# A change to a kernel

A Trainium2 kernel in raw Bass. Each change is traced through the code before it is run; then its result is given, and at the end why.

## The inputs

From the reference program:

~~~python
D_MODEL = 1024
BATCH = 1
SEQ = 1024
DEPTH = 1
N_MIXERS = 2
N_SB_LAYERS = (DEPTH + N_MIXERS - 1) // N_MIXERS
N_NSA_LAYERS = DEPTH // N_MIXERS
N_HEADS = 16
HEAD_DIM = 64
MIX_WIDTH = N_HEADS * HEAD_DIM
N_KV_HEADS = 4
GROUP = N_HEADS // N_KV_HEADS
SB_IN = 3 * MIX_WIDTH
NSA_IN = MIX_WIDTH + 6 * N_KV_HEADS * HEAD_DIM + 3 * N_HEADS
D_FF = ((8 * D_MODEL + 2) // 3 + 255) // 256 * 256
PLE_DIM = 256
Q_BLOCK = 128
REL_BUCKETS = 32
REL_MAX_DIST = 128
CMP_LEN = 32
CMP_STRIDE = 16
CMP_HIDDEN = 256
SEL_LEN = 64
SEL_TOPK = 16
WINDOW = 512
FORCED_SCORE = 100.0
EPS = 1e-6
_first_inputs = first_inputs
_narrow_inputs = first_inputs
EXPAND = 2
D_INNER = EXPAND * D_MODEL
D_CONV = D_INNER // 2
D_RET = D_INNER - D_CONV
RET_HEADS = 4
RET_QK_DIM = 256
RET_V_DIM = D_RET // RET_HEADS
CONV_WIDTH = 31
CHUNK = 128
ROPE_BASE = 10000.0
NORM_EPS = 1e-6
N_IN = 3 * D_CONV + 2 * RET_HEADS * RET_QK_DIM + 2 * D_RET
_first_inputs_2 = second_inputs
CHUNK_3 = 64
def setup_inputs(seed=0):
    out = dict(first_inputs(seed))
    for name, value in second_inputs(seed + 1).items():
        if name != "x":
            out[name + "_2"] = value
    for name, value in third_inputs(seed + 2).items():
        if name != "x":
            out[name + "_3"] = value
    return out
def setup_inputs(seed=0):
    import zlib
    import numpy as np
    out = dict(_drawn_inputs(seed))
    spreads = {}
    factors = {'conv_b_3': 2.71, 'ple_norm_w_3': 4.004}
    for name, (base, spread) in spreads.items():
        noise = np.random.default_rng([zlib.crc32(name.encode()), seed]).standard_normal(out[name].shape)
        drawn = base * np.exp(spread * noise) if base else spread * noise
        out[name] = __import__('jax').numpy.asarray(drawn.astype(out[name].dtype))
    for name, factor in factors.items():
        out[name] = (out[name] * factor).astype(out[name].dtype)
    return out
~~~

## The kernel

This version passes the check below. Parts that the changes do not touch are left out, as marked.

~~~python
from contextlib import ExitStack
import numpy as np
import concourse.bass as bass
from concourse import mybir
P = 128
D = 1024
KT = D // P
T = 1024
HALF = T // 2
F32 = mybir.dt.float32
F32R = mybir.dt.float32r
ACT = mybir.ActivationFunctionType
# ... lines 13 to 21 left out
RET_HEADS, RET_DIM = 4, 256
# ... lines 23 to 47 left out
for _name, _n, _dp, _du in PHASES:
# ... lines 49 to 68 left out
        for key in keys:
# ... lines 70 to 78 left out
        for key in keys:
# ... lines 80 to 84 left out
ATTN_UNIT, ATTN_PANEL, ATTN_FREED, ATTN_START, ATTN_FILLS, ATTN_END = attention_order()
# ... lines 86 to 94 left out
for _key in TURN_ORDER:
# ... lines 96 to 101 stand in the diff
PANEL_UNITS = {
# ... lines 103 to 111 left out
for _name in ("gate1", "s5_u", "xbc_first", "s5_z", "ssd_z", "xbc", "ssd_out", "gate3"):
    PANEL_UNITS[_name] = [2, 4]
COLS, _c = {}, 0
for _name, _n in [
    ("norm_mix", 8), ("norm_ffn", 8), ("norm_ple", 8), ("final_norm", 8),
    ("norm_g_2", 8), ("final_g_2", 8), ("norm_w_3", 8), ("ple_norm_w_3", 8), ("final_norm_w_3", 8),
    ("c_2", 8), ("ada_b_2", 24), ("conv_w_2", 8 * CONV_TAPS), ("conv_b_2", 8),
    ("conv_ln_g_2", 8), ("conv_ln_b_2", 8), ("ret_gn_g_2", 8), ("ret_gn_b_2", 8),
    ("conv_w_3", 16 * SSD_TAPS), ("conv_b_3", 16), ("s5_b_glu_3", 8), ("ssd_norm_w_3", 8),
# ... lines 121 to 126 left out
MOD_AFTER = {"ffn_first": {1: (0, 0), 2: (0, 1)}, "ffn": {1: (1, 0), 2: (1, 1), 7: (2, 0), 8: (2, 1)}}
# ... lines 128 to 138 stand in the diff
    def __add__(self, n):
# ... lines 140 to 147 left out
def units(name, i=None):
    return Count(i, UNITS[name], UNIT0[name])
def panels(name, i=None):
    return Count(i, PANELS[name], PANEL0[name])
def build(nc, ins, out, last=None):
# ... lines 153 to 157 left out
    with ctx:
        sems = {}
        def S(name):
            if name not in sems:
                sems[name] = ctx.enter_context(nc.semaphore(name))
            return sems[name]
        def sb(name, shape, dt=F32, stack=ctx):
            return stack.enter_context(nc.sbuf_tensor(name, shape, dt))
        def dram(name, shape):
            return nc.dram_tensor(name, shape, F32, kind="Internal").ap()
        banks = [ctx.enter_context(nc.psum_tensor(f"bank{b}", [P, 512], F32)) for b in range(8)]
# ... lines 169 to 176 left out
        mod = sb("mod", [P, 24])
        modg = sb("modg", [P, KT])
        eps = sb("eps", [P, 1])
# ... lines 180 to 182 left out
        dt = sb("dt", [P, CHUNKS, SSD_HEADS])
# ... lines 184 to 189 stand in the diff
        with ExitStack() as st:
            cf = sb("cf", [P, KT, 2], F32, st)
            ch = sb("ch", [P, KT, 2], F32R, st)
            cl = sb("cl", [P, KT, 2], F32R, st)
        dec = sb("dec", [P, 3, CHUNKS, SSD_HEADS])
        s5c = sb("s5c", [P, 12, S5_PAIRS])
        s5p = sb("s5p", [P, 2, S5_TAU + 1, S5_PAIRS])
        M = {name: mats[:, i, :] for i, name in enumerate(MATS)}
        def col(name, i, n=1):
            return cols[:, COLS[name][0] + i:COLS[name][0] + i + n]
        def norm_buffers(stack):
            return dict(sq=sb("sq", [P, 2, T], F32, stack), hn=sb("hn", [P, 4, HALF], F32, stack))
# ... lines 202 to 207 stand in the diff
            vtok = sb("vtok", [P, 2, CHUNKS, 2 * P], F32, st)
# ... lines 209 to 234 left out
        with ExitStack() as st:
# ... lines 236 to 238 left out
            gates = sb("gates", [P, 2, T], F32, st)
# ... lines 240 to 255 left out
        with ExitStack() as st:
# ... lines 257 to 259 left out
            cv = sb("cv", [P, KT, T], F32, st)
# ... lines 261 to 302 left out
        conv_spill = dram("conv_spill", [KT, P, T])
# ... lines 304 to 312 left out
        for th, i in ret_steps:
# ... lines 314 to 345 left out
        def ret_unit(kind, hd):
            return units("ret") + RET_UNIT[kind, hd]
# ... lines 348 to 449 left out
        def _(pe):
# ... lines 451 to 503 left out
            def s5_inputs(n):
# ... lines 505 to 508 left out
                for p in range(4):
                    for c in range(2):
                        for par in range(2):
                            rows = slice(par * S5_N, (par + 1) * S5_N)
                            mm = nc.tensor.matmul(banks[4 + c][rows, p * P:(p + 1) * P], w1[:, n % 2, c, p, rows],
                                                  u5[:, 8 * n + 2 * p + par, :], start=True, stop=True,
                                                  skip_group_check=True)
# ... lines 516 to 524 left out
            def s5_outputs(n):
# ... lines 526 to 530 left out
                for q in range(8):
                    rows = slice(q % 2 * S5_N, (q % 2 + 1) * S5_N)
                    for c in range(2):
                        mm = nc.tensor.matmul(banks[4 + q % 2][:, q // 2 * P + 1:(q // 2 + 1) * P],
                                              pb[rows, c, q // 2, :, :], s5[rows, c, 4 * n + q // 2, 0:S5_BLOCKS - 1],
# ... lines 536 to 548 stand in the diff
                    mm = nc.tensor.matmul(banks[bank + c // 4][:, c % 4 * P:(c % 4 + 1) * P],
                                          rv[:, row, c:c + 1].broadcast_to([P, P]), M["ident"], start=True, stop=True)
# ... lines 551 to 557 stand in the diff
                    norm_spread(name, 1, 2, "norm_spread")
            def out_two(unit, panel, high, low, norm=None, second=None):
# ... lines 560 to 791 left out
                        mm = nc.tensor.matmul(banks[2 + th][:, :], M["ones"], ot[:, m, th * HALF:(th + 1) * HALF],
                                              start=m == 0, stop=m == 1)
# ... lines 794 to 799 left out
                        mm = nc.tensor.matmul(banks[4][:, c:c + 1], qr[:, m, c * P:(c + 1) * P], M["ones"][:, 0:1],
                                              start=m == 0 and c == 0, stop=m == 1, skip_group_check=True)
# ... lines 802 to 831 left out
                    nc.tensor.matmul(banks[2 + th][:, :], M["ones"], acc[:, th * HALF:(th + 1) * HALF],
                                     start=True, stop=True).then_inc(S("mean_sum"), 1)
# ... lines 834 to 888 left out
                    nc.tensor.matmul(banks[seg_banks[q]][:, :], M["after"],
                                     mt[:, 4 * q:4 * q + 4, :].rearrange("p h t -> p (h t)"),
                                     start=True, stop=True).then_inc(S("seg_done"), 1)
# ... lines 892 to 917 left out
            def ssd_sums(c):
                pe.wait_ge(S("state_ready"), c + 2)
                pe.wait_ge(S("ssd_square"), c + 1)
                for g in range(SSD_GROUPS):
                    for m in range(2):
                        mm = nc.tensor.matmul(banks[7][:, g:g + 1], sq2[:, (2 * g + m) * P:(2 * g + m + 1) * P],
                                              M["ones"][:, 0:1], start=g == 0 and m == 0, stop=m == 1,
                                              skip_group_check=True)
# ... lines 926 to 963 left out
        def _(act):
            A = nc.scalar.activation
            def load_functions(table_set):
                act.add_instruction(mybir.InstLoadActFuncSet(
                    name=nc.get_next_instruction_name(), act_func_set_id=table_set, engine=act.engine,
                    ins=[], outs=[]))
# ... lines 970 to 991 stand in the diff
            def norm_high(name, i, mode="split"):
                th, k = i // KT, i % KT
                t, x = slice(th * HALF, (th + 1) * HALF), nb["hn"][:, i % 4, :]
                act.wait_ge(S("norm_scaled"), SPLIT0[name] + i + 1)
                if mode == "silu":
                    A(x, x, ACT.Silu, bias=col("conv_ln_b_2", k)).then_inc(S("norm_silu"), 1)
# ... lines 998 to 1003 left out
            def norm_highs(name, mode="split"):
                for i in range(2 * KT):
                    norm_high(name, i, mode)
            act.dma_start(cols[:, :], ins["cols"]).then_inc(S("setup"), 16)
            act.dma_start(mats[:, :, :], ins["mats"]).then_inc(S("setup"), 16)
# ... lines 1009 to 1020 stand in the diff
            act.wait_ge(S("c_ready"), 2)
# ... lines 1022 to 1033 stand in the diff
                    return
                if kind == "q":
                    if i >= 2:
                        act.wait_ge(S("scores_ready"), parts_before(8 * (i - 1)))
                    produced(act, a_unit(key))
                    A(qT[:, i % 2, u * HALF:(u + 1) * HALF], banks[u][:, :], ACT.Copy, scale=HEAD_DIM ** -0.5
                      ).then_inc(S(f"bank_free{u}"), 1)
                else:
                    if i >= 2:
                        act.wait_ge(S("value_done"), 16 * (i - 1))
                    produced(act, a_unit(key))
                    A(vtok[:, i % 2, 2 * u:2 * u + 2, :], banks[u % 2][:, :].rearrange("p (c n) -> p c n", n=2 * P),
                      ACT.Copy).then_inc(S(f"bank_free{u % 2}"), 1)
            def sigmoids(g, c):
# ... lines 1048 to 1051 left out
                for a in range(2):
                    n = parts_before(g, c) + a
                    if g >= 2:
                        act.wait_ge(S("at_full"), parts_before(g - 2, min(c, len(parts(g - 2)) - 1)) + a + 1)
# ... lines 1056 to 1059 left out
            def take_turned(g, c):
# ... lines 1061 to 1065 left out
                for a in range(2):
# ... lines 1067 to 1073 stand in the diff
            for g in range(STEPS):
# ... lines 1075 to 1090 left out
            if "ffn_first" in run:
# ... lines 1092 to 1107 left out
                def load_mod(n):
                    src = ins["mod_w"][n if isinstance(n, int) else bass.ds(n, 1)]
                    if not isinstance(n, int):
                        src = src.rearrange("o p x -> (o p) x")
                    act.dma_start(rawm[:, :, :].rearrange("p k n -> p (k n)"), src).then_inc(S("mod_in"), 16)
                act.wait_ge(S("norm_low"), SPLIT0["ffn"] + 2 * KT)
# ... lines 1114 to 1125 left out
            def side_take(name, norm):
                for m in range(2 * KT):
# ... lines 1128 to 1131 left out
                    if m >= 4:
# ... lines 1133 to 1148 stand in the diff
                    for th in range(2):
                        evicted(act, units("ffn_last") + (2 * k + th))
                    norm_square("ple", k)
# ... lines 1152 to 1158 stand in the diff
                act.wait_ge(S("conv_done"), CONV_DONE[n])
                act.dma_start(conv_spill[n], cout[:, n % 2, :] if n < KT - 1 else last_acc[:, :]
                              ).then_inc(S(f"conv_stored{n % 2}"), 16)
            def convolution(n):
# ... lines 1163 to 1170 left out
                if n == 1:
                    act.wait_ge(S("norm_low"), SPLIT0["first_final"] + 2 * KT)
                    act.dma_start(tabs[:, :, :], ins["rope"][0]).then_inc(S("tabs_in"), 16)
# ... lines 1174 to 1194 left out
            def retention(n):
# ... lines 1196 to 1216 left out
                for m in range(2):
                    A(qr[:, m, :], ot[:, m, :], ACT.Square).then_inc(S("o_square"), 1)
# ... lines 1219 to 1222 left out
                A(rv[:, 0, :], banks[4][:, 0:CHUNKS], ACT.Sqrt, bias=eps[:, 0:1], scale=1.0 / RET_DIM
                  ).then_inc(S("r_root"), 1)
# ... lines 1225 to 1230 stand in the diff
                        act.wait_ge(S("ry_done"), n * 4 + (2 * th + m + 1))
                        A(rh[:, m, t], ot[:, m, t], ACT.Copy).then_inc(S("rh_ready"), 1)
                    if n + 1 < RET_HEADS:
# ... lines 1234 to 1239 stand in the diff
                conv_store(KT - 2)
                for n in range(RET_HEADS):
# ... lines 1242 to 1251 stand in the diff
                act.wait_ge(S("norm_low"), SPLIT0["conv_ln"] + 2 * KT)
# ... lines 1253 to 1266 left out
                last = turn_unit("pw", "out", 3)
# ... lines 1268 to 1274 stand in the diff
                    n = i
                    unit = units(name, None if isinstance(i, int) else i)
# ... lines 1277 to 1443 left out
            if "glu" in run:
# ... lines 1445 to 1484 left out
                act.dma_start(pf[:, :, :], ins["p3"]).then_inc(S("side_in"), 16)
                side_high(2)
                last = turn_unit("glu", "out", 3)
                for k in range(KT):
                    for th in range(2):
                        evicted(act, last + (2 * k + th))
                    norm_square("ple3", k)
# ... lines 1492 to 1498 stand in the diff
        @block.vector
        def _(dve):
            V = nc.vector
            steps_done = 0
            def link(ins):
                nonlocal steps_done
# ... lines 1505 to 1514 stand in the diff
                link(V.tensor_tensor(rv[:, 2, :], rv[:, 1, :], rv[:, 1, :], ALU.mult))
                V.tensor_tensor(rv[:, 2, :], rv[:, 2, :], banks[4][:, KT:KT + CHUNKS], ALU.mult
                                ).then_inc(S("norm_second"), 1)
                dve.wait_ge(S("norm_root"), n + 2)
                link(V.reciprocal(rv[:, 4, :], rv[:, 3, :]))
                V.tensor_tensor(rv[:, 5, :], rv[:, 4, :], rv[:, 1, :], ALU.mult).then_inc(S("norm_inv"), 1)
            def norm_split(name, gain, mode="split", src=h):
                hn, n0 = nb["hn"], SPLIT0[name]
                spread = 2 * INV0[name]
                def scale(i):
# ... lines 1525 to 1527 left out
                    if i >= 4:
                        dve.wait_ge(S("norm_low"), n0 + i - 3)
                    V.scalar_tensor_tensor(hn[:, i % 4, :], src[:, k, th * HALF:(th + 1) * HALF], gain(k),
                                           banks[2 + th][:, :], ALU.mult, ALU.mult).then_inc(S("norm_scaled"), 1)
                def low(i):
# ... lines 1533 to 1540 left out
                    mm.then_inc(S("norm_low"), 1)
# ... lines 1542 to 1554 left out
            def gain(name):
                return lambda k: col(name, k)
            def side_low(n):
# ... lines 1558 to 1564 stand in the diff
                    for th in range(2):
                        t = slice(th * HALF, (th + 1) * HALF)
                        produced(dve, unit + (2 * n + th))
                        if gates is None:
                            V.tensor_tensor(h[:, n, t], banks[th][:, :], h[:, n, t], ALU.add
                                            ).then_inc(S(f"bank_free{th}"), 1)
# ... lines 1571 to 1577 stand in the diff
            def complex_product(link, out, x, y, tmp, conj=False, last=None):
# ... lines 1579 to 1583 left out
                if conj:
                    V.scalar_tensor_tensor(out[1], tmp[0], -1.0, tmp[1], ALU.mult, ALU.subtract).then_inc(last, 1)
                else:
                    link(TT(out[1], tmp[0], tmp[1], ALU.add))
            def s5_coefficients():
                k = [s5c[:, j, :] for j in range(12)]
                dve.wait_ge(S("s5_act"), 1)
                link(TT(k[4], k[0], k[3], ALU.mult))
                link(TT(k[6], k[1], k[3], ALU.mult))
                link(V.tensor_scalar(k[9], k[6], 1.0 / TURN, ROUND, ALU.mult, ALU.add))
                link(V.tensor_scalar(k[9], k[9], ROUND, None, ALU.subtract))
                for part in TURN_PARTS:
                    link(V.scalar_tensor_tensor(k[6], k[9], -part, k[6], ALU.mult, ALU.add))
                link(V.tensor_scalar(k[6], k[6], float(np.float32(np.pi)), -float(np.float32(np.pi)),
                                     ALU.min, ALU.max))
                V.tensor_copy(k[10], k[6]).then_inc(S("s5_angles"), 1)
                dve.wait_ge(S("s5_act"), 4)
                link(TT(k[8], k[8], k[8], ALU.mult))
                link(V.tensor_scalar(k[8], k[8], -2.0, 1.0, ALU.mult, ALU.add))
                pr, pi = s5p[:, 0], s5p[:, 1]
                link(V.memset(pr[:, 0, :], 1.0))
                link(V.memset(pi[:, 0, :], 0.0))
                link(TT(pr[:, 1, :], k[5], k[8], ALU.mult))
                link(TT(pi[:, 1, :], k[5], k[7], ALU.mult))
                for j in range(2, S5_TAU + 1):
                    complex_product(link, (pr[:, j, :], pi[:, j, :]), (pr[:, j - 1, :], pi[:, j - 1, :]),
                                    (pr[:, 1, :], pi[:, 1, :]), (k[9], k[10]))
                link(TT(k[9], k[0], k[0], ALU.mult))
                link(TT(k[10], k[1], k[1], ALU.mult))
                link(TT(k[9], k[9], k[10], ALU.add))
                link(V.reciprocal(k[11], k[9]))
                link(V.tensor_scalar(k[3], pr[:, 1, :], -1.0, None, ALU.add))
                link(TT(k[4], k[3], k[0], ALU.mult))
                link(TT(k[5], pi[:, 1, :], k[1], ALU.mult))
                link(TT(k[4], k[4], k[5], ALU.add))
                link(TT(k[5], pi[:, 1, :], k[0], ALU.mult))
                link(TT(k[6], k[3], k[1], ALU.mult))
# ... lines 1621 to 1631 stand in the diff
                    if i >= 2:
                        dve.wait_ge(S("scores_ready"), parts_before(8 * (i - 1)))
                    produced(dve, a_unit(key))
                    V.tensor_copy(kT[:, i % 2, u * HALF:(u + 1) * HALF], banks[u][:, :]
                                  ).then_inc(S(f"bank_free{u}"), 1)
                elif kind in ("out", "half"):
                    n, t = u // 2, slice(u % 2 * HALF, (u % 2 + 1) * HALF)
                    produced(dve, a_unit(key))
                    V.tensor_tensor(h[:, n, t], banks[u % 2][:, :], h[:, n, t], ALU.add
                                    ).then_inc(S(f"bank_free{u % 2}"), 1)
            def weights(g):
# ... lines 1643 to 1649 left out
                for a in range(2):
# ... lines 1651 to 1657 stand in the diff
                j, half = g // 8, g % 8 // 4
                weights(g + 1)
                for key in ATTN_FILLS[g, 0] + ATTN_FILLS[g, 1]:
                    attn_take(key)
                if g % 4 == 3:
                    dve.wait_ge(S("oh_ready"), g // 4 + 1)
                    V.tensor_tensor(ol[:, j % 2, half * HALF:(half + 1) * HALF], banks[5][:, :],
                                    oh[:, j % 2, half * HALF:(half + 1) * HALF].bitcast(F32), ALU.subtract
# ... lines 1666 to 1671 stand in the diff
# ... lines 1672 to 1682 left out
                def hidden_low(gh_before, parity, m):
                    for th in range(2):
                        dve.wait_ge(S("gh_ready"), gh_before + (2 * m + th + 1))
                        V.tensor_tensor(gl[:, parity, m, th * HALF:(th + 1) * HALF], gt[:, th, :],
                                        gh[:, parity, m, th * HALF:(th + 1) * HALF].bitcast(F32),
                                        ALU.subtract).then_inc(S("gl_ready"), 1)
                def modulation(n):
# ... lines 1690 to 1699 left out
                    V.tensor_reduce(m_, mdiag[:, :, :], mybir.AxisListType.X, ALU.add).then_inc(S("mod_step"), 1)
                    dve.wait_ge(S("mod_step"), n * 3 + 2)
                    V.tensor_tensor(m_, m_, b_, ALU.add).then_inc(S("mod_step"), 1)
# ... lines 1703 to 1707 left out
                with dve.Fori(0, TURNS["ffn"]) as i:
# ... lines 1709 to 1715 left out
# ... lines 1716 to 1723 stand in the diff
                    V.tensor_tensor(sg[:, m % 2, :], sg[:, m % 2, :], side[:, m // 2, t], ALU.mult
                                    ).then_inc(S("gated"), 1)
# ... lines 1726 to 1736 stand in the diff
                                       ).then_inc(S("gg_ready"), 1)
                dve.wait_ge(S("gg_ready"), 1)
                V.tensor_tensor(gg[:, :], modg[:, :], col("final_norm", 0, 8), ALU.mult).then_inc(S("gg_ready"), 1)
# ... lines 1740 to 1743 left out
                dve.wait_ge(S("norm_low"), SPLIT0["first_final"] + 2 * KT)
# ... lines 1745 to 1758 left out
            def conv_tap(n, k, acc, out):
                for th in range(2):
# ... lines 1761 to 1763 left out
                    if k == 0:
# ... lines 1765 to 1767 left out
                        V.tensor_scalar(o, a_in, w, col("conv_b_2", n), ALU.mult, ALU.add).then_inc(S("conv_step"), 1)
                        continue
                    dve.wait_ge(S("conv_step"), n * CONV_STEPS + (2 * k - 1 + th))
                    if k < CONV_TAPS - 1:
                        V.scalar_tensor_tensor(o, a_in, w, o, ALU.mult, ALU.add).then_inc(S("conv_step"), 1)
                    else:
                        if 2 <= n < KT - 1:
                            dve.wait_ge(S(f"conv_stored{n % 2}"), n // 2 * 16)
                        V.scalar_tensor_tensor(out(th), a_in, w, o, ALU.mult, ALU.add).then_inc(S("conv_done"), 1)
# ... lines 1777 to 1782 left out
            if "conv" in run:
                for n in range(KT - 1):
                    conv_input(n)
                    for k in range(CONV_TAPS):
# ... lines 1787 to 1792 stand in the diff
                    u0 = ret_unit("qk", n) + 4 * x
# ... lines 1794 to 1837 left out
                for th in range(2):
# ... lines 1839 to 1842 left out
                    for m in range(2):
                        dve.wait_ge(S("r_scaled"), n * 4 + (2 * th + m + 1))
                        V.scalar_tensor_tensor(ot[:, m, t], ot[:, m, t], col("ret_gn_b_2", 2 * n + m), rg[:, m, t],
                                               ALU.add, ALU.mult).then_inc(S("ry_done"), 1)
                for th in range(2):
                    t = slice(th * HALF, (th + 1) * HALF)
                    for m in range(2):
# ... lines 1850 to 1879 stand in the diff
                        for th in range(2):
                            t = slice(th * HALF, (th + 1) * HALF)
# ... lines 1882 to 2137 left out
            if "glu" in run:
                dve.wait_ge(S("h_back"), 16)
                for k in range(KT):
                    for th in range(2):
                        t = slice(th * HALF, (th + 1) * HALF)
                        produced(dve, units("ssd_out") + (2 * k + th))
                        TT(h[:, k, t], banks[th][:, :], h[:, k, t], ALU.add).then_inc(S(f"bank_free{th}"), 1)
                    dve.wait_ge(S("yg_high"), k + 1)
                    TT(y5l[:, k, :], yg[:, k % 2, :], y5h[:, k, :].bitcast(F32), ALU.subtract
                       ).then_inc(S("yg_low"), 1)
# ... lines 2148 to 2154 stand in the diff
                        for th in range(2):
# ... lines 2156 to 2168 left out
                               ).then_inc(S("vl_ready"), 1)
# ... lines 2170 to 2176 stand in the diff
# ... lines 2177 to 2180 left out
def lay_out(a):
    def tiles(w):
# ... lines 2183 to 2201 left out
    for key in sorted(ATTN_PANEL, key=lambda key: ATTN_PANEL[key]):
# ... lines 2203 to 2217 left out
    for kind, hd in RET_ORDER:
        parts = {"qk": (3, 4), "v": (5,), "out": ()}[kind]
# ... lines 2220 to 2246 left out
        elif name in ("dt_bias_3", "A_log_3", "ssd_D_3"):
# ... lines 2248 to 2293 left out
~~~

## The check

Each version is built for the chip and then run in the instruction-level simulator with its race detector on. The run must end, and the outputs must be finite and agree with the reference within bounds. A version can fail by a data race, a semaphore race, a deadlock, NaN or inf, wrong values, a read of memory that it has not written, or a refusal by the build. The simulator fills memory that was never written with NaN and refuses most reads of bytes that still belong to an earlier tile.

## Change 1, to the kernel above

~~~diff
--- before.py
+++ after.py
@@ -96,6 +96,7 @@
     _u = sum({"in": 4, "out": 16}[k] for k, _ in TURN_UNIT)
     TURN_UNIT[_key], TURN_PANEL[_key] = _u, len(TURN_FREED)
     TURN_FREED += [_u + n for n in {"in": [2, 4], "out": [8, 16]}[_key[0]]]
+CONV_LOADS = [2, 4, 0, 6]
 CONV_DONE = [2 * (n + 1) for n in range(KT)]
 S5_OUT_AFTER = {n + 7: n for n in range(8)}
 S5_ADD_AFTER = {e + 1: n for e, n in S5_OUT_AFTER.items()}
@@ -128,11 +129,17 @@
 MATS = ["ones", "ident", "after", "upto", "masked"]
 NORMS = [("mix", 1), ("ffn", 1), ("ple", 1), ("first_final", 2), ("conv_ln", 1), ("second_final", 2), ("ple3", 1),
          ("last_final", 1)]
-SQUARES_OF = dict(NORMS)
-SQUARES0, ROOT0, INV0, SPLIT0 = {}, {}, {}, {}
+NORMS_OF = dict(NORMS)
+ADDED_TILES = {"mix": 8, "conv_ln": 6, "ffn": 6, "ple": 6, "first_final": 6, "second_final": 4, "ple3": 6, "last_final": 6}
+SUMS_OF = {_name: KT - ADDED_TILES.get(_name, 1) + 1 for _name, _ in NORMS}
+SQUARES0, SUMMED0, ADDED0, ROOT0, INV0, SPLIT0 = {}, {}, {}, {}, {}, {}
 for _i, (_name, _n) in enumerate(NORMS):
-    SQUARES0[_name] = KT * sum(n for _, n in NORMS[:_i])
+    SQUARES0[_name] = KT * _i
+    SUMMED0[_name] = sum(SUMS_OF[m] for m, _ in NORMS[:_i])
+    ADDED0[_name] = sum(ADDED_TILES[m] * n - 1 for m, n in NORMS[:_i] if m in ADDED_TILES)
     ROOT0[_name], INV0[_name], SPLIT0[_name] = sum(n for _, n in NORMS[:_i]), _i, 2 * KT * _i
+def squares_added(name, k):
+    return ADDED0[name] + (2 * k + 1 if NORMS_OF[name] == 2 else k)
 class Count:
     def __init__(self, i, c, b):
         self.i, self.c, self.b = i, c, b
@@ -184,6 +191,7 @@
         da = sb("da", [P, CHUNKS, SSD_HEADS])
         with ExitStack() as st:
             rv = sb("rv", [P, 6, CHUNKS], F32, st)
+            gs = sb("gs", [P, 2, 2, KT], F32, st)
             gg = sb("gg", [P, KT], F32, st)
         dtmp = sb("dtmp", [P, CHUNKS, SSD_HEADS])
         expA = sb("expA", [P, SSD_HEADS])
@@ -202,6 +210,8 @@
         with ExitStack() as st:
             nb = norm_buffers(st)
         acc = nb["hn"][:, 0:2, :].rearrange("p a t -> p (a t)")
+        acc2 = nb["hn"][:, 2:4, :].rearrange("p a t -> p (a t)")
+        second_no = {"first_final": 0, "second_final": 1}
         with ExitStack() as st:
             qT = sb("qT", [P, 2, T], F32, st)
             kT = sb("kT", [P, 2, T], F32, st)
@@ -536,13 +546,25 @@
                                               start=c == 0, stop=c == 1, skip_group_check=True)
                 mm.then_inc(S("s5_carried"), 1)
             def norm_sum(name, k):
-                for j in range(SQUARES_OF[name]):
-                    n = SQUARES_OF[name] * k + j
-                    pe.wait_ge(S("norm_square"), SQUARES0[name] + n + 1)
+                last_added = ADDED_TILES.get(name, 1) - 1
+                if k < last_added:
+                    return
+                n = NORMS_OF[name]
+                ones = M["ones"][:, 0:1]
+                if k == last_added > 0:
+                    pe.wait_ge(S("norm_added"), squares_added(name, k))
+                    parts = [(acc, ones, slice(0, KT)), (acc2, ones, slice(KT, 2 * KT))][:n]
+                else:
+                    pe.wait_ge(S("norm_square"), SQUARES0[name] + k + 1)
+                    weights = ones if n == 1 else gs[:, second_no[name], :, k]
+                    parts = [(nb["sq"][:, k % 2, :], weights, slice(0, n * KT))]
+                for a, (x, weights, to) in enumerate(parts):
+                    sums = banks[4][:, to].rearrange("p (n c) -> p n c", c=KT)
                     for c in range(CHUNKS):
-                        mm = nc.tensor.matmul(banks[4][:, KT * j + c:KT * j + c + 1], nb["sq"][:, n % 2, c * P:(c + 1) * P],
-                                              M["ones"][:, 0:1], start=k == 0 and c == 0 and j == 0, stop=k == KT - 1, skip_group_check=True)
-                    mm.then_inc(S("norm_summed"), 1)
+                        mm = nc.tensor.matmul(sums[:, :, c], x[:, c * P:(c + 1) * P], weights,
+                                              start=k == last_added and c == 0 and a == 0, stop=k == KT - 1,
+                                              skip_group_check=True)
+                mm.then_inc(S("norm_summed"), 1)
             def norm_spread(name, row, bank, sem):
                 pe.wait_ge(S("norm_inv"), INV0[name] + 1)
                 for c in range(CHUNKS):
@@ -551,7 +573,7 @@
                     if c % 4 == 3:
                         mm.then_inc(S(sem), 1)
             def norm_end(name):
-                if SQUARES_OF[name] == 2:
+                if NORMS_OF[name] == 2:
                     norm_spread(name, 5, 2, "norm_spread")
                     norm_spread(name, 1, 5, "keep_spread")
                 else:
@@ -970,22 +992,23 @@
             def side_high(n):
                 act.wait_ge(S("side_in"), 16 * n)
                 A(ph[:, :, :], pf[:, :, :], ACT.Copy).then_inc(S("ph_ready"), 1)
-            def norm_square(name, k, src=h, gain=None):
-                for j in range(SQUARES_OF[name]):
-                    n = SQUARES_OF[name] * k + j
-                    if n >= 2:
-                        act.wait_ge(S("norm_summed"), SQUARES0[name] + n - 1)
-                    if j == 0:
-                        i = A(nb["sq"][:, n % 2, :], src[:, k, :], ACT.Square)
-                    else:
-                        i = A(nb["sq"][:, n % 2, :], src[:, k, :], ACT.Square, scale=gain(k))
-                    i.then_inc(S("norm_square"), 1)
+            def norm_square(name, k, src=h):
+                if k == 0 and name in ADDED_TILES:
+                    act.wait_ge(S("norm_low"), SPLIT0[name])
+                    A(acc[:, :], src[:, k, :], ACT.Square).then_inc(S("norm_square"), 1)
+                    return
+                added = ADDED_TILES.get(name, 0)
+                if k >= 2 and 1 <= k - 2 < added:
+                    act.wait_ge(S("norm_added"), squares_added(name, k - 2))
+                elif k >= 2:
+                    act.wait_ge(S("norm_summed"), SUMMED0[name] + max(k - 1 - max(added - 1, 0), 0))
+                A(nb["sq"][:, k % 2, :], src[:, k, :], ACT.Square).then_inc(S("norm_square"), 1)
             def norm_root(name):
                 A(rv[:, 4, 0:1], eps[:, 0:1], ACT.Sqrt)
-                act.wait_ge(S("norm_summed"), SQUARES0[name] + KT * SQUARES_OF[name])
+                act.wait_ge(S("norm_summed"), SUMMED0[name] + SUMS_OF[name])
                 A(rv[:, 0, :], banks[4][:, 0:CHUNKS], ACT.Sqrt, bias=eps[:, 0:1], scale=1.0 / D
                   ).then_inc(S("norm_root"), 1)
-                if SQUARES_OF[name] == 2:
+                if NORMS_OF[name] == 2:
                     act.wait_ge(S("norm_second"), sum(n == 2 and ROOT0[m] <= ROOT0[name] for m, n in NORMS))
                     A(rv[:, 3, :], rv[:, 2, :], ACT.Sqrt, bias=eps[:, 0:1], scale=1.0 / D
                       ).then_inc(S("norm_root"), 1)
@@ -1009,12 +1032,6 @@
             for k in range(0, KT, 2):
                 act.dma_start(h[:, k:k + 2, :], ins["x"][:, k:k + 2, :]).then_inc(S(f"x_in{k // 2}"), 16)
             act.dma_start(s5c[:, 0:3, :], ins["s5_small"]).then_inc(S("s5_small_in"), 16)
-            act.wait_ge(S("eps"), 1)
-            for k in range(KT):
-                act.wait_ge(S(f"x_in{k // 2}"), 16)
-                norm_square("mix", k)
-            norm_root("mix")
-            norm_highs("mix")
             act.wait_ge(S("setup"), 32)
             for m in range(2):
                 A(cf[:, :, m], col("c_2", 0, KT), ACT.Silu).then_inc(S("c_ready"), 1)
@@ -1022,12 +1039,12 @@
             A(ch[:, :, :], cf[:, :, :], ACT.Copy).then_inc(S("c_ready"), 1)
             A(identr[:, :], M["ident"], ACT.Copy)
             A(maskr[:, :], M["masked"], ACT.Copy).then_inc(S("maskr_ready"), 1)
-            act.wait_ge(S("s5_small_in"), 16)
-            A(s5c[:, 3, :], s5c[:, 2, :], ACT.Exp).then_inc(S("s5_act"), 1)
-            act.wait_ge(S("s5_angles"), 1)
-            A(s5c[:, 5, :], s5c[:, 4, :], ACT.Exp).then_inc(S("s5_act"), 1)
-            A(s5c[:, 7, :], s5c[:, 6, :], ACT.Sin).then_inc(S("s5_act"), 1)
-            A(s5c[:, 8, :], s5c[:, 6, :], ACT.Sin, scale=0.5).then_inc(S("s5_act"), 1)
+            act.wait_ge(S("eps"), 1)
+            for k in range(KT):
+                act.wait_ge(S(f"x_in{k // 2}"), 16)
+                norm_square("mix", k)
+            norm_root("mix")
+            norm_highs("mix")
             def attn_take(key):
                 kind, i, u = key
                 if kind not in ("q", "v"):
@@ -1067,7 +1084,15 @@
                     n = parts_before(g, c) + a
                     act.wait_ge(S("at_full"), n + 1)
                     A(at_[:, a, c * HALF:c * HALF + w], banks[6 + n % 2][:, :w], ACT.Copy).then_inc(S("at_ready"), 1)
-            for key in ATTN_START:
+            for key in ATTN_START[:2]:
+                attn_take(key)
+            act.wait_ge(S("s5_small_in"), 16)
+            A(s5c[:, 3, :], s5c[:, 2, :], ACT.Exp).then_inc(S("s5_act"), 1)
+            act.wait_ge(S("s5_angles"), 1)
+            A(s5c[:, 5, :], s5c[:, 4, :], ACT.Exp).then_inc(S("s5_act"), 1)
+            A(s5c[:, 7, :], s5c[:, 6, :], ACT.Sin).then_inc(S("s5_act"), 1)
+            A(s5c[:, 8, :], s5c[:, 6, :], ACT.Sin, scale=0.5).then_inc(S("s5_act"), 1)
+            for key in ATTN_START[2:]:
                 attn_take(key)
             for g in range(2):
                 sigmoids(g, 0)
@@ -1133,16 +1158,16 @@
                         norm_high(norm, m - 4)
                 for i in range(2 * KT - 4, 2 * KT):
                     norm_high(norm, i)
-            def gate_take(name, g, norm, gain):
+            def gate_take(name, g, norm):
                 for m in range(2 * KT):
                     produced(act, units(name) + m)
                     if m >= 2:
                         act.wait_ge(S("h_added"), 16 * g + m - 1)
                     A(sg[:, m % 2, :], banks[m % 2][:, :], ACT.Sigmoid).then_inc(S(f"bank_free{m % 2}"), 1)
                     if m % 2 and m >= 3:
-                        norm_square(norm, m // 2 - 1, gain=gain)
+                        norm_square(norm, m // 2 - 1)
                 act.wait_ge(S("h_added"), 16 * g + 16)
-                norm_square(norm, KT - 1, gain=gain)
+                norm_square(norm, KT - 1)
                 norm_root(norm)
             if "side1" in run:
                 for k in range(KT):
@@ -1152,7 +1177,7 @@
                 norm_root("ple")
                 side_take("side1", "ple")
             if "gate1" in run:
-                gate_take("gate1", 0, "first_final", lambda k: col("final_norm", k))
+                gate_take("gate1", 0, "first_final")
             if "conv" in run:
                 norm_highs("first_final", "mod")
             def conv_store(n):
@@ -1225,6 +1250,11 @@
                 if n == 0:
                     act.wait_ge(S("conv_stored0"), KT // 2 * 16)
                     act.wait_ge(S("conv_stored1"), (KT // 2 - 1) * 16)
+                if n == RET_HEADS - 1:
+                    act.wait_ge(S("conv_stored1"), KT // 2 * 16)
+                    for k in CONV_LOADS[:3]:
+                        act.dma_start(cv[:, k:k + 2, :], conv_spill[k:k + 2].rearrange("k p t -> p k t")
+                                      ).then_inc(S("cv_in"), 16)
                 for th in range(2):
                     t = slice(th * HALF, (th + 1) * HALF)
                     for m in range(2):
@@ -1234,6 +1264,11 @@
                         ret_v(n + 1, 1, th)
                 if n + 1 < RET_HEADS:
                     act.dma_start(tabs[:, :, :], ins["rope"][n + 1]).then_inc(S("tabs_in"), 16)
+                else:
+                    act.wait_ge(S("rl_ready"), n * 2 + 2)
+                    k = CONV_LOADS[3]
+                    act.dma_start(cv[:, k:k + 2, :], conv_spill[k:k + 2].rearrange("k p t -> p k t")
+                                  ).then_inc(S("cv_in"), 16)
             if "ret" in run:
                 for half in range(2):
                     ret_v(0, half)
@@ -1242,10 +1277,8 @@
                     retention(n)
             if "pw" in run:
                 all_evicted(act, "ret")
-                act.wait_ge(S("conv_stored1"), KT // 2 * 16)
-                act.dma_start(cv[:, :, :], conv_spill.rearrange("k p t -> p k t")).then_inc(S("cv_in"), 16)
-                act.wait_ge(S("ln_centered"), 2 * KT)
                 for k in range(KT):
+                    act.wait_ge(S("ln_centered"), 2 * k + 2)
                     norm_square("conv_ln", k, cv)
                 norm_root("conv_ln")
                 norm_highs("conv_ln", "silu")
@@ -1268,7 +1301,7 @@
                 for k in range(KT):
                     for th in range(2):
                         evicted(act, last + (2 * k + th))
-                    norm_square("second_final", k, gain=lambda k: col("final_g_2", k))
+                    norm_square("second_final", k)
                 norm_root("second_final")
             def spill_tiles(name, first, func, permuted=False):
                 for i in turns(act, 4):
@@ -1492,7 +1525,7 @@
                 norm_root("ple3")
                 side_take("side3", "ple3")
             if "gate3" in run:
-                gate_take("gate3", 1, "last_final", None)
+                gate_take("gate3", 1, "last_final")
             for k in range(KT):
                 act.wait_ge(S("h_final"), 2 * k + 2)
                 act.dma_start(out[:, k, :], h[:, k, :]).then_inc(S("stored"), 16)
@@ -1505,10 +1538,26 @@
                 steps_done += 1
                 ins.then_inc(S("vector_step"), 1)
                 dve.wait_ge(S("vector_step"), steps_done)
+            def norm_add(name, k):
+                if k >= ADDED_TILES[name]:
+                    return
+                dve.wait_ge(S("norm_square"), SQUARES0[name] + k + 1)
+                if k:
+                    dve.wait_ge(S("norm_added"), squares_added(name, k - 1))
+                    V.tensor_tensor(acc[:, :], acc[:, :], nb["sq"][:, k % 2, :], ALU.add
+                                    ).then_inc(S("norm_added"), 1)
+                if NORMS_OF[name] == 2:
+                    weight = gs[:, second_no[name], 1, k:k + 1]
+                    if k:
+                        mm = V.scalar_tensor_tensor(acc2[:, :], nb["sq"][:, k % 2, :], weight, acc2[:, :], ALU.mult,
+                                                    ALU.add)
+                    else:
+                        mm = V.tensor_scalar(acc2[:, :], acc[:, :], weight, None, ALU.mult)
+                    mm.then_inc(S("norm_added"), 1)
             def norm_inverse(name):
                 n = ROOT0[name]
                 dve.wait_ge(S("norm_root"), n + 1)
-                if SQUARES_OF[name] == 1:
+                if NORMS_OF[name] == 1:
                     V.reciprocal(rv[:, 1, :], rv[:, 0, :]).then_inc(S("norm_inv"), 1)
                     return
                 link(V.reciprocal(rv[:, 1, :], rv[:, 0, :]))
@@ -1558,7 +1607,7 @@
                 dve.wait_ge(S("ph_ready"), n)
                 V.tensor_tensor(pl[:, :, :], pf[:, :, :], ph[:, :, :].bitcast(F32), ALU.subtract
                                 ).then_inc(S("pl_ready"), 1)
-            def add_tiles(unit, gates=None, half_way=None):
+            def add_tiles(unit, gates=None, half_way=None, norm=None, then=None):
                 for n in range(KT):
                     if n == KT // 2 and half_way is not None:
                         half_way()
@@ -1571,7 +1620,19 @@
                         else:
                             V.scalar_tensor_tensor(h[:, n, t], banks[th][:, :], gates(n), h[:, n, t],
                                                    ALU.mult, ALU.add).then_inc(S(f"bank_free{th}"), 1)
+                    if norm is not None and n:
+                        norm_add(norm, n - 1)
+                    if then is not None:
+                        then(n)
             dve.wait_ge(S("setup"), 32)
+            link(V.memset(gs[:, :, 0, :], 1.0))
+            for n, name in enumerate(["final_norm", "final_g_2"]):
+                link(V.tensor_tensor(gs[:, n, 1, :], col(name, 0, KT), col(name, 0, KT), ALU.mult))
+            dve.wait_ge(S("c_ready"), 3)
+            V.tensor_tensor(cl[:, :, :], cf[:, :, :], ch[:, :, :].bitcast(F32), ALU.subtract
+                            ).then_inc(S("cl_ready"), 1)
+            for k in range(KT):
+                norm_add("mix", k)
             norm_inverse("mix")
             norm_split("mix", gain("norm_mix"))
             TT = V.tensor_tensor
@@ -1621,11 +1682,6 @@
                 link(TT(k[5], k[5], k[6], ALU.subtract))
                 link(TT(k[0], k[4], k[11], ALU.mult))
                 link(TT(k[1], k[5], k[11], ALU.mult))
-            dve.wait_ge(S("s5_small_in"), 16)
-            s5_coefficients()
-            dve.wait_ge(S("c_ready"), 3)
-            V.tensor_tensor(cl[:, :, :], cf[:, :, :], ch[:, :, :].bitcast(F32), ALU.subtract
-                            ).then_inc(S("cl_ready"), 1)
             def attn_take(key):
                 kind, i, u = key
                 if kind == "k":
@@ -1651,7 +1707,11 @@
                     dve.wait_ge(S("scanned"), 2 * g + a + 1)
                     V.tensor_tensor(ab[:, g % 2, a, 0:w - 1], ab[:, g % 2, a, 0:w - 1], fb[:, g % 2, a, 1:w], ALU.mult
                                     ).then_inc(S("a_ready"), 1)
-            for key in ATTN_START:
+            for key in ATTN_START[:4]:
+                attn_take(key)
+            dve.wait_ge(S("s5_small_in"), 16)
+            s5_coefficients()
+            for key in ATTN_START[4:]:
                 attn_take(key)
             weights(0)
             for g in range(STEPS):
@@ -1666,6 +1726,8 @@
                                     ).then_inc(S("ol_ready"), 1)
             for key in ATTN_END:
                 attn_take(key)
+                if key[2] % 2 and key[2] >= 3:
+                    norm_add("ffn", key[2] // 2 - 1)
             if "ffn_first" in run:
                 norm_inverse("ffn")
                 norm_split("ffn", gain("norm_ffn"))
@@ -1716,8 +1778,8 @@
                     add_tiles(unit + 32)
                     hidden_low(i * 8 + 8, 0, 1)
                 modulation(MOD_BATCHES - 1)
-                add_tiles(units("ffn_last"))
-            def gate_add(name, g):
+                add_tiles(units("ffn_last"), norm="ple")
+            def gate_add(name, g, norm):
                 for m in range(2 * KT):
                     t = slice(m % 2 * HALF, (m % 2 + 1) * HALF)
                     evicted(dve, units(name) + m)
@@ -1726,11 +1788,13 @@
                     dve.wait_ge(S("gated"), 16 * g + m + 1)
                     V.tensor_tensor(h[:, m // 2, t], h[:, m // 2, t], sg[:, m % 2, :], ALU.add
                                     ).then_inc(S("h_added"), 1)
+                    if m % 2 and m >= 3:
+                        norm_add(norm, m // 2 - 1)
             if "side1" in run:
                 norm_inverse("ple")
                 norm_split("ple", gain("norm_ple"))
             if "gate1" in run:
-                gate_add("gate1", 0)
+                gate_add("gate1", 0, "first_final")
             if "conv" in run:
                 dve.wait_ge(S("mod_step"), 3 * MOD_BATCHES)
                 V.scalar_tensor_tensor(modg[:, :], mod[:, 8:16], 1.0, col("norm_g_2", 0, 8), ALU.add, ALU.mult
@@ -1787,6 +1851,17 @@
                         conv_tap(n, k, lambda th: banks[2 + th][:, :],
                                  lambda th: cout[:, n % 2, th * HALF:(th + 1) * HALF])
                 conv_input(KT - 1)
+            def conv_total(n):
+                tiles = [k + m for k in CONV_LOADS for m in range(2)]
+                if n + 1 == KT:
+                    return
+                dve.wait_ge(S("cv_in"), 16 * ((n + 1) // 2 + 1))
+                if n == 0:
+                    V.tensor_tensor(acc[:, :], cv[:, tiles[0], :], cv[:, tiles[1], :], ALU.add
+                                    ).then_inc(S("mean_acc"), 2)
+                    return
+                dve.wait_ge(S("mean_acc"), n + 1)
+                V.tensor_tensor(acc[:, :], acc[:, :], cv[:, tiles[n + 1], :], ALU.add).then_inc(S("mean_acc"), 1)
             def retention(n):
                 dve.wait_ge(S("tabs_in"), n * 16 + 16)
                 for x, dst in enumerate((qr, kr)):
@@ -1850,30 +1925,27 @@
                         dve.wait_ge(S("rh_ready"), n * 4 + (2 * th + m + 1))
                         mm = V.tensor_tensor(rl[:, m, t], ot[:, m, t], rh[:, m, t].bitcast(F32), ALU.subtract)
                     mm.then_inc(S("rl_ready"), 1)
-                add_tiles(ret_unit("out", n), lambda n: mod[:, 16 + n:17 + n])
+                add_tiles(ret_unit("out", n), lambda n: mod[:, 16 + n:17 + n], then=conv_total if n == RET_HEADS - 1 else None)
             if "ret" in run:
                 for n in range(RET_HEADS):
                     retention(n)
             if "pw" in run:
-                dve.wait_ge(S("cv_in"), 16)
-                V.tensor_tensor(acc[:, :], cv[:, 0, :], cv[:, 1, :], ALU.add).then_inc(S("mean_acc"), 2)
-                for k in range(2, KT):
-                    dve.wait_ge(S("mean_acc"), k)
-                    V.tensor_tensor(acc[:, :], acc[:, :], cv[:, k, :], ALU.add
-                                    ).then_inc(S("mean_acc"), 1)
-                for th in range(2):
-                    dve.wait_ge(S("mean_sum"), th + 1)
-                    for k in range(KT):
+                for k in range(KT):
+                    for th in range(2):
+                        if k == 0:
+                            dve.wait_ge(S("mean_sum"), th + 1)
                         c_ = cv[:, k, th * HALF:(th + 1) * HALF]
                         V.scalar_tensor_tensor(c_, banks[2 + th][:, :], -1.0 / D, c_, ALU.mult, ALU.add
                                                ).then_inc(S("ln_centered"), 1)
+                    if k:
+                        norm_add("conv_ln", k - 1)
                 dve.wait_ge(S("ln_centered"), 2 * KT)
                 norm_inverse("conv_ln")
                 norm_split("conv_ln", gain("conv_ln_g_2"), "silu", cv)
                 for kind, i in TURN_ORDER:
                     unit = turn_unit("pw", kind, i)
                     if kind == "out":
-                        add_tiles(unit, lambda n: mod[:, 16 + n:17 + n])
+                        add_tiles(unit, lambda n: mod[:, 16 + n:17 + n], norm="second_final" if i == 3 else None)
                         continue
                     dve.wait_ge(S("cg_in"), i * 16 + 16)
                     for m in range(2):
@@ -2148,7 +2220,8 @@
                 for kind, i in TURN_ORDER:
                     unit = turn_unit("glu", kind, i)
                     if kind == "out":
-                        add_tiles(unit, half_way=(lambda: side_low(2)) if i == 3 else None)
+                        add_tiles(unit, half_way=(lambda: side_low(2)) if i == 3 else None,
+                                  norm="ple3" if i == 3 else None)
                         continue
                     dve.wait_ge(S("z5_in"), 16 * (i + 1))
                     for m in range(2):
@@ -2170,7 +2243,7 @@
                 norm_inverse("ple3")
                 norm_split("ple3", gain("ple_norm_w_3"))
             if "gate3" in run:
-                gate_add("gate3", 1)
+                gate_add("gate3", 1, "last_final")
                 norm_inverse("last_final")
                 dve.wait_ge(S("norm_spread"), 2 * INV0["last_final"] + 2)
                 for k in range(KT):
~~~

### Trace

1. Hunks in order.
- `CONV_LOADS = [2, 4, 0, 6]`: four pairs of conv tiles.
- Tables `ADDED_TILES`, `SUMS_OF`, `SUMMED0`, `ADDED0`, `squares_added`: bases for `norm_summed` and the new `norm_added`.
- `gs` [P,2,2,KT], 128 bytes per partition, beside `rv`; `acc2` over `hn[:, 2:4]`.
- PE `norm_sum`: bank 4, reading `acc`, `acc2`, `sq`, `gs`; `norm_end` reads the renamed `NORMS_OF`.
- ACT `norm_square`: writes `acc` or `sq`; new waits. `norm_root` thresholds.
- ACT: mix norm moved after the `c_ready` work; s5 Exp/Sin after `ATTN_START[:2]`.
- `gate_take` loses its gain.
- ACT `retention`: at n = 3, four loads of `cv`, each adding 16 to `cv_in`; the single load in `pw` goes.
- ACT `pw`: `ln_centered` wait per k.
- DVE: `norm_add`, `gs` setup, `cl` moved earlier, s5 coefficients after `ATTN_START[:4]`, `norm_add` in `add_tiles`, `gate_add` and `ATTN_END`.
- DVE: `conv_total` during the last retention output; centring loop reordered.

2. Do the `norm_added` counts agree? For one norm, k=0 adds nothing and k=1..5 add one each: 5 = `ADDED_TILES * 1 - 1`. `squares_added(k)` is base+k, right at k=1 (1) and k=5 (5). For two norms k=0 adds 1, then two per k: after k=5, 11 = 6*2-1, and 2k+1 = 11. For `second_final` with 4: 7 = 2*3+1. Counts match.

3. Can `sq` be overwritten early? With 6 added tiles, k=2 (slot 0) takes the `norm_summed` branch with `SUMMED0+max(1-5,0)`, so the earlier norm's sums are over. k=3 waits for add 1, k=6 for add 4, k=7 for add 5. For `second_final` (4 added), k=6 waits for `SUMMED0+2`: sums at k=3 and k=4 give 2, and k=4 was slot 0. k=7 waits for 3, covering k=5. k=1 follows the previous `norm_root`, which waited for every sum. Mix with 8 added has one sum, and its k=7 waits for add 5. Reuse is ordered.

4. Does DVE accumulate safely? At k≥1 it waits `squares_added(name, k - 1)`, which covers DVE's own previous `acc` and `acc2` writes, and for two norms also the k=0 read of `acc` by `acc2`. The k=0 ACT write of `acc` waits for `norm_low >= SPLIT0[name]`, after the previous norm's last DVE reads of `hn`. The next overwrite of `hn` by `scale` follows `norm_inv` and spread, hence PE's sums. `acc2` is first written by `tensor_scalar` at k=0, before any read. No stale read here.

5. Is the two-column matmul right? The moving operand `gs[:, s, :, k]` is [128,2] and the output `sums[:, :, c]` is columns c and 8+c of bank 4. `start` holds once, at the first matmul with c=0 and a=0. By the Trainium skill's PSUM page, that clears the whole bank's written bits, so the other columns overwrite on their first write and add thereafter. `acc` into columns 0..7 and `acc2` into 8..15 fit that. Row 1 of `gs` holds the squared gain, row 0 ones. Closed.

6. Is `gs` written before use? DVE memsets and multiplies with `link` after `setup` 32, before any `norm_add`; PE's first use follows a `norm_added` increment issued later on DVE. `gs` shares its region with the later buffer `dtmp`; its first write is in omitted lines, presumably after `second_final`.

7. Startup order: ACT gives `c_ready` 3 before mix, DVE waits for 3 and then adds. ACT takes two start keys, then raises `s5_act` 1; DVE takes four keys, then answers with `s5_angles`. DVE's four keys ask nothing of the s5 work in the printed lines. No cycle visible.

8. Could `norm_sum(k=5)` hold PE before it produces tile 6, which DVE must add before `norm_add(5)`? The call positions in `out_two` are left out; nothing printed decides it.

9. `pw` centring: `ln_centered` 2 follows both `mean_sum` waits, so PE has finished reading `acc` before ACT writes Square there. `norm_add("conv_ln", k-1)` lags by one tile. Ordered.

10. The conv loads. ACT at n = 3 runs `for k in CONV_LOADS[:3]:` with `act.dma_start(cv[:, k:k + 2, :], ...).then_inc(S("cv_in"), 16)`, with no wait between the three. The fourth follows `rl_ready` 8, which says nothing about the first three having landed.

11. DVE `conv_total`: n=0 waits `16*((0+1)//2+1)` = 16 and reads tiles 2 and 3. n=1 waits 32 and reads tile 4; n=2 waits 32 and reads tile 5; n=3 waits 48 and reads tile 0; n=5 waits 64 and reads tile 6; n=6 waits 64 and reads tile 7. `mean_acc` goes 2, 3, ..., 8, as PE expected before.

12. Does `cv_in >= 16` mean that the first load is complete? All three are issued at once. The Trainium skill's DMA page says that a DMA's 16 counts come from engines that finish independently, that completion is not FIFO per issuing engine, and that two DMAs in flight on one semaphore can fill each other's count. Here 10 counts of load one and 6 of load two reach 16 while part of tiles 2 and 3 is stale. The same holds at 32 and 48; only 64, when all four have landed, is unambiguous.

13. Does something else order them? DVE reaches `conv_total(0)` only after `ret_unit("out", 3)` tile 0, which depends on ACT's `rh` copies issued after the loads. Issue precedes those copies, but DMA completion is not waited for anywhere printed. Lateness makes early arrival likely but does not order the increments. The input loads use a separate `x_in{k // 2}` per pair; the old `cv_in` had a single increment and a wait for 16.

14. Forecast: the norm arithmetic looks sound. The `cv_in` waits at 16, 32 and 48 can be met by increments of different loads on any schedule, and should be reported as a semaphore race before any value is compared. Omitted placements of `norm_sum` and aliasing under `cv` and `acc` leave smaller risks of a hang or data race.

Verdict before the run: it fails with a semaphore race (chance of passing: 12 in 100).

### Result

The version failed with a semaphore race.

~~~text
SemaphoreRace: DVE (I-24270) waits for semaphore $223 cv_in >= 16, which can be met by Activation (I-19580) (incremented it to 16) and also by Activation (I-19592) (incremented it to 64): on hardware the wait may pass after either.
~~~

## Trying a fix

Step 12 found this fault. I-24270 is DVE's first `conv_total` wait, `cv_in >= 16`; I-19580 and I-19592 are Activation loads taking the shared count to 16 and 64. Each load can have its own semaphore; the finished `x_in0` to `x_in3`, each standing at 16, supply four.

~~~diff
--- before.py
+++ after.py
@@ -1255,5 +1255,5 @@
                     for k in CONV_LOADS[:3]:
                         act.dma_start(cv[:, k:k + 2, :], conv_spill[k:k + 2].rearrange("k p t -> p k t")
-                                      ).then_inc(S("cv_in"), 16)
+                                      ).then_inc(S(f"x_in{k // 2}"), 16)
                 for th in range(2):
                     t = slice(th * HALF, (th + 1) * HALF)
@@ -1269,5 +1269,5 @@
                     k = CONV_LOADS[3]
                     act.dma_start(cv[:, k:k + 2, :], conv_spill[k:k + 2].rearrange("k p t -> p k t")
-                                  ).then_inc(S("cv_in"), 16)
+                                  ).then_inc(S(f"x_in{k // 2}"), 16)
             if "ret" in run:
                 for half in range(2):
@@ -1856,5 +1856,5 @@
                 if n + 1 == KT:
                     return
-                dve.wait_ge(S("cv_in"), 16 * ((n + 1) // 2 + 1))
+                dve.wait_ge(S(f"x_in{CONV_LOADS[(n + 1) // 2] // 2}"), 32)
                 if n == 0:
                     V.tensor_tensor(acc[:, :], cv[:, tiles[0], :], cv[:, tiles[1], :], ALU.add
~~~

Pairs 2, 4, 0 and 6 raise `x_in1`, `x_in2`, `x_in0` and `x_in3` from 16 to 32. Each wait for 32 needs its own load in full, and ACT's startup waits for 16 precede the new increments. No semaphore is added. A left-out use of `x_in` is a small risk; the larger ones are the aliasing of `acc` or `cv` with retention buffers and the left-out placement of `norm_sum`, which the first fault could have hidden. Chance of passing: 66 in 100.

The patched version passed the check.

The pass confirms that the split loads with a semaphore per pair are free of the reported race in the simulator; the patched version was not run on a chip. The patch cures the fault and adds no order between the loads, so their overlap is kept. It gives up only the meaning of `x_in`, which now counts `cv` pairs too. That no left-out line waits on `x_in` in a harmful way was a guess, which the pass supports.

## Why change 1 failed

The deciding rule is on the Trainium skill's DMA page: a partial count does not say that a load's data has landed, and two DMAs in flight on one semaphore can fill each other's count. A load's increment that a wait did not count is safe only when ordered after that wait or after the increments it counted, and the issue order of the loads alone gives neither here.

On a chip the sums could be wrong: the page records stale partitions on trn2, in one test program, from this sharing. The kernel before change 1 used one load and one wait for 16.

The trace in hindsight. Steps 10 to 12 decided it, and they hold: the three unwaited loads, the partial waits and the page's rule that counts of loads in flight mix. The message sets the increment to 64 against the first wait, so a load beyond the two in step 12's example is likely a party too. Step 13 says that the `rh` copies are issued after the loads. That is true of the first three only: the fourth waits for `rl_ready` 8, which DVE raises after those copies.

Step 6 ("presumably after") and step 8 (call positions in `out_two`) rested on left-out lines. The patched version leaves both places as they were, so the simulator saw no hang or overwrite there; that settles nothing about the chip. The trace named no second fault.

To carry over. When one DMA is split into several that are in flight together, check that every wait below the final total is on a semaphore that no load outside its count can raise, unless that load is ordered after the wait or after the increments it counts, because partial counts of one shared semaphore do not say which load has landed.
